# A change to a kernel

A Trainium2 kernel in Tile. Each change is traced through the code before it is run; then its result is given, and at the end why.

## The inputs

From the reference program:

~~~python
D_MODEL = 1024
BATCH = 1
SEQ = 128
DEPTH = 1
DEC_BATCH = 1
DEC_SEQ = 512
PAST_LEN = 256
GRID_W = 64
ML_HEADS = 4
ML_HEAD_DIM = D_MODEL // ML_HEADS
ML_WIDTH = ML_HEADS * ML_HEAD_DIM
DA_HEADS = 8
DA_HEAD_DIM = D_MODEL // (2 * DA_HEADS)
DA_V_DIM = 2 * DA_HEAD_DIM
DA_QK_WIDTH = 2 * DA_HEADS * DA_HEAD_DIM
DA_WIDTH = DA_HEADS * DA_V_DIM
D_FF = 2816
N_MOD = 9
N_GATE_COLS = 4 * ML_HEADS
CHUNK = 128
Q_BLOCK = 128
ROPE_BASE = 10000.0
EPS = 1e-6
IN_SIZES = (ML_WIDTH, ML_WIDTH, ML_WIDTH, ML_WIDTH, N_GATE_COLS,
            DA_QK_WIDTH, DA_QK_WIDTH, DA_WIDTH, D_MODEL, D_MODEL)
D_IN = 4 * ML_WIDTH + N_GATE_COLS + 2 * DA_QK_WIDTH + DA_WIDTH + 2 * D_MODEL
kernel_name = 'diffusion_hybrid_mlstm_diffattn_step'
~~~

The reference program's inputs, by name, type and shape:

~~~text
x_prompt: float32 [1, 128, 1024]
x_sample: float32 [1, 512, 1024]
c: float32 [1, 1024]
cache_k: float32 [1, 1, 256, 8, 2, 64]
cache_v: float32 [1, 1, 256, 8, 128]
state_C: float32 [1, 1, 2, 4, 256, 256]
state_n: float32 [1, 1, 2, 4, 256]
state_m: float32 [1, 1, 2, 4]
c_ctx: float32 [1024]
w_ada: float32 [1, 1024, 9216]
b_ada: float32 [1, 9216]
g_norm: float32 [1, 3, 1024]
ffn1_w1: float32 [1, 1024, 2816]
ffn1_w3: float32 [1, 1024, 2816]
ffn1_w2: float32 [1, 2816, 1024]
ffn2_w1: float32 [1, 1024, 2816]
ffn2_w3: float32 [1, 1024, 2816]
ffn2_w2: float32 [1, 2816, 1024]
w_in: float32 [1, 1024, 9232]
b_gate: float32 [1, 16]
g_qn: float32 [1, 64]
g_kn: float32 [1, 64]
lam_q1: float32 [1, 64]
lam_k1: float32 [1, 64]
lam_q2: float32 [1, 64]
lam_k2: float32 [1, 64]
g_sub: float32 [1, 128]
g_mh: float32 [1, 4, 256]
w_br_m: float32 [1, 1024, 1024]
w_br_d: float32 [1, 1024, 1024]
w_out: float32 [1, 1024, 1024]
~~~

## The kernel

This version passes the check below. Parts that the changes do not touch are left out, as marked.

~~~python
from contextlib import ExitStack, contextmanager
import concourse.bass as bass
import concourse.tile as tile
from concourse import mybir
from concourse._compat import with_exitstack
F32 = mybir.dt.float32
F32R = mybir.dt.float32r
BF16 = mybir.dt.bfloat16
AF = mybir.ActivationFunctionType
ALU = mybir.AluOpType
AX = mybir.AxisListType
PSUM = bass.MemoryType.PSUM
# ... lines 13 to 19 left out
KT = D // 128
# ... lines 21 to 26 left out
def tile_trunk(ctx: ExitStack, tc: tile.TileContext, a: dict):
# ... lines 28 to 68 left out
    rawp = ctx.enter_context(tc.tile_pool(name="raw", bufs=2))
    wp = ctx.enter_context(tc.tile_pool(name="wring", bufs=2))
# ... lines 71 to 73 left out
    def dma(out, in_):
        ins = nc.sync.dma_start(out=out, in_=in_)
        if in_order[0]:
            tc.keep_in_program_order(ins)
        return ins
    def load(pool, shape, src, **kw):
        t = pool.tile(shape, F32, **kw)
        dma(t, src)
        return t
    right = ExitStack()
    ntmp = right.enter_context(tc.tile_pool(name="ntmp", bufs=1, side="right"))
    def residual():
        stack = ExitStack()
        pool = stack.enter_context(tc.tile_pool(name="x1", bufs=1, side="right", reuse_waits="tile"))
# ... lines 88 to 108 left out
    def half(hf):
        return slice(hf * HALF, (hf + 1) * HALF)
    def load_raw(src):
        return load(rawp, [128, 2048], src, tag="raw", name="raw")
    def split_into(h, lo, src, raw=None):
        raw = load_raw(src) if raw is None else raw
# ... lines 115 to 117 left out
    def split_w(src, pool=None, tag="w", raw=None):
        p = pool or wp
        h = p.tile([128, 2048], F32R, tag=tag + "H", name="wH")
        lo = p.tile([128, 2048], F32R, tag=tag + "L", name="wL")
        return split_into(h, lo, src, raw)
    def mm3(ps, lh, ll, rh, rl, first, last):
        mm(ps, lh, rh, start=first, stop=False)
        mm(ps, lh, rl, start=False, stop=False)
        mm(ps, ll, rh, start=False, stop=last)
# ... lines 127 to 129 left out
        def tile(self, shape, dtype, tag, name):
            i = self.order.pop(0)
            self.order.append(i)
            return self.pool.tile(shape, dtype, tag=f"b{i}", name=name)
# ... lines 134 to 137 left out
    def rstd_of(pool, ss, inv_n, shape, tag, bufs=1, ytag=None, ybufs=1):
# ... lines 139 to 171 left out
            pool.tile([128, KT, T], F32R, tag="hH", name="hH"),
            pool.tile([128, KT, T], F32R, tag="hL", name="hL"),
# ... lines 174 to 190 left out
        return psum.tile([128, 512], F32, tag="mm", name="ps_f")[:, :HALF]
    class Granule:
        def __init__(self, nk, fetch):
            self.nk, self.fetch = nk, fetch
        def load(self):
            self.raw = rawp.tile([128, 2048], F32, tag="raw", name="raw")[:, : 512 * self.nk].rearrange("p (k n) -> p k n", n=256)
            self.loaded = self.fetch(self.raw)
            return self.loaded
        def two(self, pool, tag, n, bufs):
            return [pool.tile([128, n], F32R, tag=tag + c, name="w" + tag, bufs=bufs)[:, : n // 4 * self.nk] for c in "HL"]
        def parts(self, fp):
            nk, raw = self.nk, self.raw
            lo, hi = raw[:, :, 0:128], raw[:, :, 128:256]
# ... lines 204 to 245 left out
    class Winograd:
        begun = None
        def operand_sums(self, pair):
# ... lines 249 to 268 left out
            def low(i, r):
                kh, hf = places[i][0]
                ks = slice(2 * r, 2 * r + 2)
                next_of_vec(SS[i][:, 1, ks], a[r][kh][hf], SS[i][:, 0, ks].bitcast(F32), ALU.subtract)
# ... lines 273 to 277 left out
            def of(*todo):
# ... lines 279 to 290 left out
        def copy_of(self, p, tag, bufs=1, **kw):
# ... lines 292 to 434 left out
            def f(raw):
                n = b1 - b0
                for h in range(2):
                    ins = dma(raw[:, h * n : (h + 1) * n], self.w2[b0:b1, :, h, 256 * j : 256 * j + 256].rearrange("b p n -> p b n"))
                return ins.ins
# ... lines 440 to 630 left out
    class Columns:
        def __init__(self, n):
            self.todo, self.then, self.next, self.left = list(range(n)), {}, [], [8] * (n // 8)
        def place(self, n, csil, load, ahead=2):
            self.n, self.csil, self.load, self.ahead = n, csil, load, ahead
            self.fetch()
# ... lines 637 to 640 left out
        def tile(self, behind=None):
            self.n -= 1
            n, (raw, junk) = self.todo.pop(0), self.next.pop(0)
            ct = 16 + n
            with ExitStack() as st:
                if behind is not None:
                    st.enter_context(tc.issue_after(behind.ins))
                for v in range(2):
                    placed(vec.tensor_tensor_reduce(
                        out=junk, in0=raw, in1=self.csil[:, v, :], op0=ALU.mult, op1=ALU.add, scale=1.0, scalar=0.0,
                        accum_out=mod[:, ct, v : v + 1],
                    ))
            self.fetch()
            m = n // 8
            self.left[m] -= 1
            if self.left[m] == 0:
                j = slice(16 + 8 * m, 24 + 8 * m)
                tt(vec, mod[:, j, :], mod[:, j, :], b_ada[:, j, None].to_broadcast([128, 8, 2]), ALU.add)
                if m in self.then:
                    self.then[m]()
# ... lines 661 to 663 left out
    with ExitStack() as ph:
        fp = ph.enter_context(tc.tile_pool(name="ffn1", bufs=1))
        psum = Banks(ph.enter_context(tc.tile_pool(name="ps1", bufs=1, space=PSUM)))
# ... lines 667 to 674 left out
        class Opening:
# ... lines 676 to 678 left out
            def load(self, k):
                self.raw[k] = load(fp, [128, 2048], a["w_ada_k"][k], tag=("s1", "s2", "s4", "SO")[k % 4], name="raw_a")
# ... lines 681 to 746 left out
            def norm(self, hf, d):
                c0 = hf * HALF
                h, lo = hs.hh(d, hf)
# ... lines 750 to 758 left out
        raws = [rawp.tile([128, 2048], F32, tag="raw", name="raw") for _ in range(2)]
# ... lines 760 to 771 left out
        def step(ps, k, hf, between=None):
            h, lo = hs.hh(k, hf)
# ... lines 774 to 790 left out
        psum.order = [4, 5, 6]
# ... lines 792 to 815 left out
        psum.order = [0, 1, 2, 3, 4, 5, 6, 7]
        first = acc()
        psum.order = [4, 5, 6]
# ... lines 819 to 857 left out
        psum.order = [4, 5, 6, 7, 0, 1, 2, 3]
        second = acc()
        w1 = [fp.tile([128, n], F32R, tag=tag, name="w" + tag, bufs=bufs) for tag, n, bufs in (("gA", 2048, 1), ("gB", 2048, 1))]
        for k in range(KT):
# ... lines 862 to 866 left out
            if k == 5:
# ... lines 868 to 870 left out
                for f in range(2):
                    hs.gate_plain(f, 0, (first[f, 0], first[f, 1]))
# ... lines 873 to 876 left out
        def whole_units(w, gate, order):
            for f, hf in order:
                p = acc_tile(psum)
                for k in range(KT):
                    mm3(p, w.w(0, k, f), w.w(1, k, f), *hs.hh(k, hf), k == 0, k == KT - 1)
# ... lines 882 to 897 left out
        def load_columns(src):
            raw = ada_p[0].tile([128, D], F32, tag="raw", name="raw_a", bufs=2)
            nc.gpsimd.dma_start(out=raw, in_=src)
            return raw, ada_p[1]
        ada = ExitStack()
        ada_p = []
        def begin_columns():
            with tc.issue_after(hs.work[1][0].split_at):
                fourth()
            x_stack.close()
            pool = ada.enter_context(tc.tile_pool(name="ada", bufs=1, side="right", reuse_waits="tile"))
            csil = pool.tile([128, 2, D], F32, name="csil")
            dma(csil, a["c_rows"].partition_broadcast(128))
# ... lines 911 to 913 left out
            columns.place(11, csil, load_columns)
        box = {}
        places = []
        def add_pair(g):
            ps = slice(2 * g, 2 * g + 2)
# ... lines 919 to 922 left out
        def freed():
                t = hp.tile([128, 2, 2, 4, HALF], F32, tag="hL", name="ada").rearrange("p a b c n -> p (a b c n)")
                raws[:] = [t[:, :D], t[:, D : 2 * D]]
                junks[0] = t[:, 2 * D : 2 * D + D // 2].bitcast(BF16)
                columns.place(4, places[0], load_columns_down)
        def modulation(i, at):
            adds(i, at)
            if i < 20:
# ... lines 931 to 934 left out
                elif at and i == 18:
                    csil = fp.tile([128, 2, D], F32, tag="gB", name="csil")
                    places.append(csil)
                    dma(csil, csil_dram.partition_broadcast(128))
                    ada.close()
                    box["x"] = residual()
            elif at or 20 < i < 24 or i >= 28:
                if (i, at) == (20, 1):
# ... lines 943 to 946 left out
                    raws.insert(0, raws.pop())
                    junks[:] = [g[:, 2 * D :].bitcast(BF16)]
                    columns.place(9, places[0], load_columns_down, 4)
                for _ in range(TILES.get((i, at), 0)):
                    columns.tile(hs.at_vec)
        raws, junks = [], []
        def load_columns_down(src):
            raws.append(raws.pop(0))
            nc.gpsimd.dma_start(out=raws[0], in_=src)
# ... lines 956 to 960 left out
        def to_mixing(d, hf):
# ... lines 962 to 964 left out
            if d % 2:
                dma(x_dram[:, d - 1 : d + 1, half(hf)], box["x"][1][:, d - 1 : d + 1, half(hf)])
# ... lines 967 to 969 left out
        def norm2(psum, hf):
            rs = stats[hf].rstd(psum)
            xa, (hH, hL), shift = box["x"][1], hh2, m_of(3)
            for g in range(4):
                xs = xa[:, 2 * g : 2 * g + 2, half(hf)]
                tt(vec, xs, xs, rs[:, None, :].to_broadcast([128, 2, HALF]), ALU.mult)
                for d in (2 * g, 2 * g + 1):
                    for s0, s1, j in SEGS[hf]:
                        xd, sc, sh = xa[:, d, s0:s1], scale[:, 1, d, j : j + 1], shift[:, d, j : j + 1]
                        act(hH[:, d, s0:s1], xd, AF.Identity, scale=sc, bias=sh)
# ... lines 980 to 983 left out
                ins = tt(vec, hL[:, 2 * g : 2 * g + 2, half(hf)], xs, hH[:, 2 * g : 2 * g + 2, half(hf)].bitcast(F32), ALU.subtract)
# ... lines 985 to 991 left out
    hH, hL = hh2
    def tok_unit(psum, w, i, evac):
        wh, wl = w
        p = psum.tile([128, 512], F32, tag="mm", name="ps_t")
        p = p[:, :256]
        tok = slice(i * 128, (i + 1) * 128)
        for k in range(KT):
            mm3(p, hH[:, k, tok], hL[:, k, tok], wh[:, k * 256 : (k + 1) * 256], wl[:, k * 256 : (k + 1) * 256], k == 0, k == KT - 1)
        evac(p, i)
    def tok_group(psum, jobs, between):
        ps = [psum.tile([128, 512], F32, tag="mm", name="ps_t")[:, :256] for _ in jobs]
        for k in range(KT):
            for ((wh, wl), i, _), p in zip(jobs, ps):
                tok = slice(i * 128, (i + 1) * 128)
                mm3(p, hH[:, k, tok], hL[:, k, tok], wh[:, k * 256 : (k + 1) * 256], wl[:, k * 256 : (k + 1) * 256], k == 0, k == KT - 1)
            between(k)
        for (_, i, evac), p in zip(jobs, ps):
            evac(p, i)
    def feat_unit(psum, w, mt, hf, evac, z=None):
        cs = half(hf)
# ... lines 1012 to 1015 left out
        evac(p, mt, hf)
    def feat_step(p, w, mt, cs, z, k):
        wh, wl = w
        zH, zL = z[k] if z else (hH[:, k], hL[:, k])
        col = k * 256 + mt * 128
        mm3(p, wh[:, col : col + 128], wl[:, col : col + 128], zH[:, cs], zL[:, cs], k == 0, k == KT - 1)
    class Fill:
        def __init__(self):
            self.q = []
# ... lines 1025 to 1037 stand in the diff
        def low(self):
            if self.lows:
                self.lows.pop(0)()
                return True
        def prefetch(self, i):
            self.high(i)
# ... lines 1044 to 1068 stand in the diff
            for _ in range(n):
                self.one()
        def pace(self, us, slots):
            self.due, self.rate = 0.0, us / slots
        def slot(self, least=1, weight=1.0):
            self.due += self.rate * weight
            while self.q and (least > 0 or self.due > 1.4):
                self.one()
                least -= 1
        def drain(self, keep=0):
            while len(self.q) > keep:
# ... lines 1080 to 1085 stand in the diff
        ]
    aT_dram = dp.tile([128, KT, T], F32, name="aT_dram")
    zT_dram = dp.tile([128, KT, T], F32, name="zT_dram")
    v_dram = dp.tile([4, 128, 5, 256], F32, name="v_dram")
    o_dram = dp.tile([128, KT, T], F32, name="o_dram")
    gm_dram = dp.tile([128, KT, T], F32, name="gm_dram")
# ... lines 1092 to 1097 left out
    mix = ctx.enter_context(ExitStack())
    gq_p = mix.enter_context(tc.tile_pool(name="mlgate", bufs=1))
    ident = load(gq_p, [128, 128], a["ident"], name="ident")
    identr = gq_p.tile([128, 128], F32R, name="identr")
    vec.tensor_copy(identr, ident)
    cols = gq_p.tile([128, 5, 4, 8], F32, name="cols")
# ... lines 1104 to 1111 stand in the diff
        wgH = wide_p.tile([128, KT, 128], F32R, tag="BH", name="wgH", bufs=2)
        wgL = wide_p.tile([128, KT, 128], F32R, tag="BL", name="wgL", bufs=2)
        act(wgH, raw, AF.Copy)
        tt(vec, wgL, raw, wgH.bitcast(F32), ALU.subtract)
        ps = ps_s.tile([128, 1536], F32, tag="sc", name="ps_g")
        def step(hf, k):
            cs = half(hf)
            mm3(ps[:, 512 * hf : 512 * hf + HALF], wgH[:, k, :], wgL[:, k, :], hH[:, k, cs], hL[:, k, cs], k == 0, k == KT - 1)
        return ps, step
    def gate_rows(gt, ps):
# ... lines 1122 to 1126 left out
        for hf in range(2):
            cs = half(hf)
# ... lines 1129 to 1151 left out
        for d0, fl in ((0, False), (32, True)):
            r = slice(d0, d0 + 4)
# ... lines 1154 to 1160 left out
        for t, srcs in ((Ml, M), (bl, b)):
            vec.tensor_copy(t[0:32], srcs[0:32, 127::128])
            vec.tensor_copy(t[32:64], srcs[32:64, 0::128])
# ... lines 1164 to 1196 left out
    def gate_cols():
        j, Q = Q_at[0]
        for i0, n in ((0, 4), (4, 1)):
            p = psum.tile([128, 4, 128], F32, tag="mm", name="ps_c")
            for i in range(n):
                tr(p[:, i, :], Q[:, (i0 + i) * 128 : (i0 + i + 1) * 128], ident)
            vec.tensor_copy(
                cols[:, i0 : i0 + n, 2 * j : 2 * j + 2, :].rearrange("p i q (d h) -> p i (q d) h", d=2),
# ... lines 1205 to 1213 stand in the diff
        sq = rope_place("q")
        act(sq, raw, AF.Square)
        ss = rope_p[0].tile([128, 20], F32, tag="ss", name="ss", bufs=2)
        vec.tensor_reduce(out=ss, in_=sq.rearrange("p t (g d) -> p (t g) d", d=64), axis=AX.X, op=ALU.add)
        rs = rstd_of(rope_p[0], ss, 1.0 / 64, [128, 20], "qk")
# ... lines 1219 to 1234 left out
    def project_q(pr, now=lambda f: f()):
        def make():
            q_tok[pr] = t = (ap if pr % 2 else qk).tile([128, 5, 256], F32, tag="qtok", name="q_tok")
            def evac(p, i):
                act(t[:, i, :], p, AF.Copy)
                if i == 4:
                    now(lambda: qk_norm_rope(t, tabs[0]))
            return evac
        return a["w_dq"][pr], make
    def project_k(pr, now=lambda f: f()):
        def make():
            t = (ap if pr % 2 else qk).tile([128, 5, 256], F32, tag="ktok", name="k_tok")
            k_tok[pr] = t
            def evac(p, i):
                act(t[:, i, :], p, AF.Copy)
                def whole():
                    qk_norm_rope(t, tabs[1])
                    nc.sync.dma_start(out=a["new_k"][:, pr * 256 : (pr + 1) * 256], in_=t[:, 4, :])
                if i == 4:
                    now(whole)
            return evac
        return a["w_dk"][pr], make
    def project_v(pr):
        def make():
            v_tok[pr] = t = ap.tile([128, 7, 256], F32, tag="vtok", name="v_tok", bufs=2)
            nc.sync.dma_start(out=t[:, 4:6, :], in_=a["cache_v"][:, :, pr * 256 : (pr + 1) * 256])
            def evac(p, i):
                act(t[:, i if i < 4 else 6, :], p, AF.Copy)
                if i == 4:
                    nc.sync.dma_start(out=a["new_v"][:, pr * 256 : (pr + 1) * 256], in_=t[:, 6, :])
            return evac
        return a["w_dv"][pr], make
    class Head:
        def __init__(self, hd):
            self.hd = hd
            self.pr, self.h = divmod(hd, 2)
# ... lines 1271 to 1274 left out
        def pack_queries(self):
            hs = slice(self.h * 128, (self.h + 1) * 128)
            qv = q_tok[self.pr][:, :, hs].rearrange("p t (c d) -> p t c d", c=2)
# ... lines 1278 to 1280 left out
        def pack_keys(self):
            hs = slice(self.h * 128, (self.h + 1) * 128)
            kv = self.kv = k_tok[self.pr][:, :, hs].rearrange("p t (c d) -> p t c d", c=2)
# ... lines 1284 to 1286 left out
        def turn_features(self, pk, dst, key, ev):
            for i0, n in ((0, 2), (2, 2), (4, 1)):
# ... lines 1289 to 1293 left out
                o = 768 if key and i0 == 4 else i0 * 128
                ev(dst[:, :, o : o + n * 128].rearrange("p c (i t) -> p c i t", i=n), p[:, :, :n, :].bitcast(F32))
        def queries(self):
# ... lines 1297 to 1304 left out
            ck = load(ap, [128, 2, 256], a["cache_kd"][:, self.hd], tag="asq", name="ck")
# ... lines 1306 to 1312 left out
        def scores(self, qi):
            s = ps_s.tile([128, 1536], F32, tag="sc", name="sc")
            qs = slice(qi * 128, (qi + 1) * 128)
            qT, kH, kL = self.qT, self.kH, self.kL
            for c in range(2):
                if qi < 4:
# ... lines 1319 to 1326 left out
            if qi < 4:
# ... lines 1328 to 1332 left out
            self.s[qi] = sv, 768 if qi < 4 else 128, mn, sm, rc
        def soft(self, qi):
            sv, w, mn, sm, rc = self.s[qi]
            p0 = ap.tile([128, 768], F32, tag="p0", name="p0", bufs=2)
            p1 = ap.tile([128, 768], F32, tag="p1", name="p1")
            for c, p in enumerate((p0, p1)):
                self.exp = act(p[:, :w], sv[:, c, :], AF.Exp, bias=mn[:, c : c + 1], scale=-1.0, accum_out=sm[:, c : c + 1])
            self.s[qi] = p0, p1, w, sm, rc
        def mix(self, qi):
            p0, p1, w, sm, rc = self.s[qi]
# ... lines 1343 to 1346 left out
            self.s[qi] = (p0, rc)
        def turn(self, qi):
            p0, rc = self.s[qi]
            nk = 6 if qi < 4 else 1
# ... lines 1351 to 1357 left out
            self.s[qi] = (wT, rc)
        def values(self, qi):
            wT, rc = self.s.pop(qi)
            nk = 6 if qi < 4 else 1
            p = psum.tile([128, 512], F32, tag="mm", name="ps_o")
            p = p[:, :128]
            for k in range(nk):
                kk = k if qi < 4 else 6
                mm(p, wT[:, k, :], v_tok[self.pr][:, kk, self.h * 128 : (self.h + 1) * 128], start=k == 0, stop=k == nk - 1)
            ts(self.ao[:, qi, :], p, rc[:, 0:1], ALU.mult)
# ... lines 1368 to 1375 left out
        def finish(self):
# ... lines 1377 to 1381 left out
                act(aT[:, i0 * 128 : (i0 + n) * 128], p.rearrange("p a b -> p (a b)")[:, : n * 128], AF.Copy, scale=gs[0])
            nc.sync.dma_start(out=aT_dram[:, self.hd, :], in_=aT)
    def gate_evac(dst, g, pool):
        def f(p, mt, hf):
            t = pool().tile([128, HALF], F32, tag="stage", name="stage", bufs=2)
            act(t, p, AF.Copy)
# ... lines 1388 to 1396 stand in the diff
    def pairs(tag, name):
        return [pair(tag, i, name) for i in range(4)]
    def load_columns_raw(src):
        t = rawp.tile([128, 2048], F32, tag="raw", name="raw_a")
        dma(t[:, :D], src)
        return t[:, :D], t[:, D : D + D // 2].bitcast(BF16)
    mqT, mkT = {}, {}
    def load_queries(h):
        mqT[h] = pair("q", h, "mqT")
        nc.sync.dma_start(out=mqT[h], in_=mq_dram[:, 2 * h : 2 * h + 2, :])
    def load_keys(h):
        mkT[h] = pair("k", h, "mkT")
        nc.sync.dma_start(out=mkT[h], in_=mk_dram[:, 2 * h : 2 * h + 2, :])
    def v_evac(h):
        def f(p, i):
            t = ap.tile([128, HALF], F32, tag="stage", name="stage", bufs=2)
            act(t[:, 0:256], p, AF.Copy)
            nc.sync.dma_start(out=v_dram[h][:, i, :], in_=t[:, 0:256])
        return f
    def feature(src, evac):
        fill.granule(src, lambda: feat_units(psum, evac()))
    def token(project):
        src, make = project
# ... lines 1420 to 1437 stand in the diff
        def __init__(self, kh, hf):
            self.k0, self.cs = 4 * kh, half(hf)
        def __getitem__(self, at):
            return (hH, hL)[at[1]][:, self.k0 + at[2], self.cs]
    class Gates(Winograd):
        at_sigmoid = None
        def __init__(self, fp, tmp, psum):
# ... lines 1445 to 1447 left out
            qk = [(a[n], dst, h, f) for h in range(4) for n, dst, f in (("w_mq", mq_dram, self.query), ("w_mk", mk_dram, self.plain))]
            o = [(a["w_mo"], o_dram, h, self.opening) for h in range(4)]
            self.work = []
            for src, dst, g, f in gate[:5] + qk[:3] + o[:1] + qk[3:5] + o[1:2] + qk[5:7] + o[2:3] + qk[7:] + o[3:] + gate[5:]:
                gr = Granule(4, lambda raw, src=src[g]: dma(raw, src))
                if f == self.query:
                    gr.scaled = dict(scale=0.0625)
                self.work.append([gr, lambda i: self.ops[i], self.done(dst, g, f), lambda i: None])
        def place_of_fourth(self):
            return self.fp.tile([128, 2, 4, HALF], F32R, tag="s6", name="S")
        def plain(self, t, p, u):
            if u is None:
# ... lines 1460 to 1462 left out
        def query(self, t, p, u):
            if u is None:
# ... lines 1465 to 1467 left out
        def opening(self, t, p, u):
            if self.at_sigmoid is None:
                with tc.issue_after(at_rope[0].ins):
                    tc.keep_in_program_order(nc.scalar.preload_act_table_set("sigmoid_and_others"))
            if u is not None:
# ... lines 1473 to 1475 left out
        def done(self, dst, g, out):
            def f(mt, hf, p, u):
                t = self.tmp.tile([128, HALF], F32, tag=("nsq", "nt")[mt], name="g_out", bufs=2)
                out(t, p, u)
                nc.sync.dma_start(out=dst[:, 2 * g + mt, half(hf)], in_=t)
            return f
    ropes, tabs, nlam, gs, rope_p = [], [], [None], [None], [None]
    wide = ExitStack()
    wide_p = wide.enter_context(tc.tile_pool(name="wide", bufs=1))
    G = Gates(wide_p, ntmp, psum)
    (src_q, e_q), (src_k, e_k) = project_q(0, ropes.append), project_k(0, ropes.append)
# ... lines 1487 to 1498 left out
    heads = [Head(hd) for hd in range(8)]
    gates = ExitStack()
    tok_group(psum, [(w_q, i, e_q) for i in (2, 3, 4)], lambda k: None)
# ... lines 1502 to 1506 left out
    x_stack.close()
    tok_group(psum, [(w_k, i, e_k) for i in (2, 3, 4)], lambda k: None)
# ... lines 1509 to 1512 left out
    def tables():
        tab0 = rope_p[0].tile([128, 4, 4, 64], F32, tag="pk", name="tab0", bufs=2)
        cosT, sinT, lamv = tab0[:, 0], tab0[:, 1], tab0[:, 2]
        g_q, g_k = (load(qk, [128, 64], a[n].partition_broadcast(128), name=n) for n in ("g_qn", "g_kn"))
# ... lines 1517 to 1520 left out
        gs[0] = load(qk, [128, 1], a["g_sub"], name="gs")
        ts(gs[0], gs[0], 1.0 - LAM_INIT, ALU.mult)
        ldot = qk.tile([128, 2], F32, name="ldot")
# ... lines 1524 to 1528 left out
        lexp = qk.tile([128, 2], F32, name="lexp")
        act(lexp, ldot, AF.Exp)
        nlam[0] = qk.tile([128, 1], F32, name="nlam")
        stt(nlam[0], lexp[:, 1:2], -LAM_INIT, lexp[:, 0:1], ALU.add, ALU.subtract)
        for nm, g in (("q", g_q), ("k", g_k)):
            A = qk.tile([128, 4, 64], F32, name="ropeA" + nm)
            B = qk.tile([128, 4, 64], F32, name="ropeB" + nm)
# ... lines 1536 to 1539 left out
            tabs.append((A, B, g))
    early = ExitStack()
    rope_p[0] = early.enter_context(tc.tile_pool(name="early", bufs=1, side="right", reuse_waits="tile"))
    def between(i, at):
# ... lines 1544 to 1546 left out
        elif (i, at) == (4, 1):
            early.close()
            pool = ada.enter_context(tc.tile_pool(name="adag", bufs=1, side="right", reuse_waits="tile"))
# ... lines 1550 to 1552 left out
            columns.place(len(IN_GATES), csil, load_columns)
        elif (i, at) == (len(G.work) - 2, 0):
            fill.q[0][3] = load_raw(fill.q[0][0])
        elif (i, at) == (len(G.work) - 1, 1):
            natural_log_exp()
            fill.prefetch(0)
        if (i, at) in IN_GATES:
            columns.tile(G.at_vec)
    IN_GATES = [(i, 1) for i in range(5, 17)]
    ada = ExitStack()
    G.products(G.work, between, narrow=2)
# ... lines 1564 to 1569 stand in the diff
    heads[0].pack()
    fill.units(3)
    heads[0].queries()
    fill.units(2)
    heads[0].keys(0)
    fill.units(2)
# ... lines 1576 to 1579 left out
    fill.units(2)
    fill.eager = False
    ROWS = {(0, 0): 1, (1, 0): 1, (1, 1): 1, (2, 0): 2}
    def aside(hd, qi, part):
        if hd == 0:
            for _ in range(ROWS.get((qi, part), 0)):
                next(rows, None)
        if part == 0:
            with written():
                fill.low()
        if part == 1 and hd == 1 and qi in (1, 2):
            gate_load(qi - 1)
        if part == 0 and hd == 1 and qi in (2, 3):
            gate_cols()
    one = (1, 0)
    UNITS = {hd: (one,) * 5 + ((1, 1, 1),) for hd in range(7)}
    UNITS[5] = UNITS[6] = (one,) * 5 + ((1, 1, 0),)
    UNITS[7] = (one,) * 4 + ((0, 0), (0, 0))
    late = None
    for hd in range(8):
        H = heads[hd]
        for qi in range(5):
            n = UNITS[hd][qi]
            with written():
                H.scores(qi)
                if qi > 0:
                    H.turn(qi - 1)
                H.soft(qi)
            aside(hd, qi, 0)
            fill.units(n[0])
            with written():
                H.mix(qi)
            if late is not None:
                late()
                late = None
            if qi > 0:
                with written():
                    H.values(qi - 1)
            if qi == 3 and hd < 7:
                with written():
                    heads[hd + 1].pack()
# ... lines 1621 to 1628 stand in the diff
        n = UNITS[hd][-1]
        with written():
            H.turn(4)
        if hd < 7:
            N = heads[hd + 1]
            N.queries()
            fill.units(n[0])
# ... lines 1636 to 1639 left out
            fill.units(n[1])
            N.keys(1)
            with written():
                fill.ahead()
            fill.units(n[2])
            late = H.finish
        else:
            fill.eager = True
            fill.units(1)
            H.values(4)
            H.finish_norm()
            fill.drain(2)
# ... lines 1652 to 1658 stand in the diff
    ada_p = ada.enter_context(tc.tile_pool(name="ada2", bufs=1, side="right"))
    mp = ml.enter_context(tc.tile_pool(name="ml", bufs=1, reuse_waits="tile"))
    psum = ml.enter_context(tc.tile_pool(name="ps3", bufs=8, space=PSUM, reuse_waits="tile"))
    mask = load(mp, [128, 2, 128], a["mask"], name="mask")
    fill.pace(0.6, 1)
    class Memory:
# ... lines 1665 to 1667 left out
        def load(self, fetch=nc.sync.dma_start):
            h = self.h
            self.P = mp.tile([128, 5, 2, 128], F32, tag="P", name="P", bufs=2)
            self.va = mp.tile([128, 5, 258], F32, tag="va", name="va", bufs=2)
            for d in range(2):
                fetch(
                    out=self.P[:, :, d, :], in_=nm_dram[32 * d + h].partition_broadcast(128).rearrange("p (c t) -> p c t", c=5)
                )
            fetch(out=self.va[:, :, 0:256], in_=v_dram[h])
            vec.memset(self.va[:, :, 256:257], 1.0)
            vec.memset(self.va[:, :, 257:258], 0.0)
            with ExitStack() as st:
              if h == 1:
                st.enter_context(tc.issue_after(mem[0].at_P.ins))
              for d in range(2):
                tt(vec, self.P[:, :, d, :], self.P[:, :, d, :], mask[:, d, None, :].to_broadcast([128, 5, 128]), ALU.add)
            self.ktok = mp.tile([128, 5, 256], F32, tag="ktok", name="mktok", bufs=2)
            self.hs = mp.tile([128, 5, 256], F32, tag="hs", name="hs", bufs=2)
        def load_c(self):
            self.C = [load(mp, [128, 2, 258], a["c_aug"][d, self.h], tag=f"C{d}", name="C", bufs=2) for d in range(2)]
        def prep(self, i):
            h = self.h
            q, k = mqT[h], mkT[h]
            tok = slice(i * 128, (i + 1) * 128)
            p = psum.tile([128, 512], F32, tag="mm", name="ps_k")
            for dt in range(2):
                tr(p[:, dt * 128 : (dt + 1) * 128], k[:, dt, tok], ident)
# ... lines 1695 to 1697 left out
            for dt in range(2):
                mm(p, k[:, dt, tok], q[:, dt, tok], start=dt == 0, stop=dt == 1)
# ... lines 1700 to 1702 left out
        def cell(self, i, d, accumulate, inter, update):
            h = self.h
            hd = 4 * d + h
# ... lines 1706 to 1709 left out
            tok = slice(i * 128, (i + 1) * 128)
            num = p1
            if inter:
                p2 = psum.tile([128, 512], F32, tag="mm", name="ps_n2")
                p2 = p2[:, :258]
                for dt in range(2):
                    mm(p2, mqT[h][:, dt, tok], C[:, dt, :], start=dt == 0, stop=dt == 1)
                num = mp.tile([128, 258], F32, tag="num", name="num", bufs=3)
                self.nums.append(act(num, p2, AF.Copy, scale=cols[:, i, 2, hd : hd + 1]))
                tt(vec, num, p1, num, ALU.add)
            if update:
                wv_ = mp.tile([128, 258], F32, tag="wv", name="wv", bufs=2)
                act(wv_, va[:, i, :], AF.Copy, scale=cols[:, i, 1, hd : hd + 1])
# ... lines 1723 to 1739 left out
            ts(den, num[:, 256:257], cols[:, i, 3, hd : hd + 1], ALU.max)
# ... lines 1741 to 1756 left out
        def finish(self, i):
# ... lines 1758 to 1762 left out
            tok = slice(i * 128, (i + 1) * 128)
            tt(vec, so[:, :, tok], p[:, 0:256].rearrange("p (a b) -> p a b", a=2), so[:, :, tok], ALU.mult)
            if self.h == 3:
                for dt in range(2):
                    z = zHL[6 + dt]
                    act(z[0][:, tok], so[:, dt, tok], AF.Copy)
                    tt(vec, z[1][:, tok], so[:, dt, tok], z[0][:, tok].bitcast(F32), ALU.subtract)
            elif i == 4:
                nc.sync.dma_start(out=zT_dram[:, 2 * self.h : 2 * self.h + 2, :], in_=so)
    def split_part(src, dst):
        act(dst[:, 0], src, AF.Copy)
        tt(vec, dst[:, 1], src, dst[:, 0].bitcast(F32), ALU.subtract)
        return dst[:, 0], dst[:, 1]
    aHL = []
    def attended():
        k = len(aHL)
        if k % 3 == 0:
            attended.raw = load(rawp, [128, min(3, KT - k), T], aT_dram[:, k : min(k + 3, KT), :], tag="raw", name="a_raw")
        if k < 4:
            t = in_pools["k"].tile([128, 2, T], F32R, tag=f"k{k}", name="aHL")
# ... lines 1783 to 1785 left out
        aHL.append(split_part(attended.raw[:, k % 3], t))
    mem = [Memory(h) for h in range(4)]
    in_order[0] = True
    mem[0].load(dma)
    mem[0].load_c()
    csil2 = ada_p.tile([128, 2, D], F32, name="csil")
# ... lines 1792 to 1797 stand in the diff
    for i in range(5):
        mem[0].prep(i)
        fill.slot(0, 0.5)
    for h in range(4):
        m = mem[h]
        later = [[] for _ in range(10)]
        if h < 3:
            mem[h + 1].load()
            for i in range(5):
                later[3 + i].append(lambda i=i: mem[h + 1].prep(i))
        if h > 0:
            for i in range(5):
                later[4 + i].append(lambda i=i: mem[h - 1].finish(i))
        if h == 3:
            for k in range(KT):
                later[2 + k].append(attended)
        later[9].append(m.gate)
        steps = [(s, 0, s >= 2, True, s < 3) if d == 0 else (3 - s, 1, s >= 2, True, s < 3) for s in range(4) for d in range(2)]
        steps += [(4, d, d == 1, False, True) for d in range(2)]
        for n, (st, then) in enumerate(zip(steps, later)):
# ... lines 1818 to 1822 left out
            fill.slot(0)
        m.stats()
    fill.drain()
# ... lines 1826 to 1829 left out
    def gate_of(src, g, mt, hf, **kw):
        if (mt, hf) == (0, 0):
            sig[0] = kw.pop("pool").tile([128, 2, T], F32, name="sig", **kw)
            nc.sync.dma_start(out=sig[0], in_=src[:, 2 * g : 2 * g + 2, :])
            act(sig[0], sig[0], AF.Sigmoid)
        return sig[0][:, mt, half(hf)]
    def d_evac(g):
        def f(p, mt, hf):
            t = gate_of(gd_dram, g, mt, hf, pool=mp, tag=("ktok", "P", "va", "hs")[g], bufs=2)
            ml_vec[0] = tt(vec, y1[g][:, mt, half(hf)], p, t, ALU.mult)
        return f
    ml_vec = [None]
    for g in range(4):
        fill.granule(a["w_brd"][g], feat_units(psum, d_evac(g), aHL))
    for i in range(5):
        with ExitStack() as st:
            if i == 0:
                st.enter_context(tc.issue_after(mem[3].nums[-2].ins))
            fill.one()
        mem[3].finish(i)
    for k in range(6):
        if k % 3 == 0:
            raw = load(rawp, [128, 3, T], zT_dram[:, k : k + 3, :], tag="raw", name="z_raw")
# ... lines 1853 to 1855 left out
    def load_columns_so(src):
        turn.append(turn.pop(0))
        t = mp.tile([128, 2, T], F32, tag=turn[0], name="raw_a", bufs=1 + (turn[0] == "ktok")).rearrange("p a t -> p (a t)")[:, :D]
        nc.gpsimd.dma_start(out=t, in_=src)
        return t, junk
    junk = mp.tile([128, 2, 258], F32, tag="N", name="junk", bufs=1).rearrange("p a n -> p (a n)")[:, : D // 2].bitcast(BF16)
    columns.place(5, csil2, load_columns_so, 2)
    for k in range(11):
        fill.one()
        if k % 2 == 0 and columns.n:
            columns.tile(ml_vec[0])
    ml.close()
    mix.close()
    psum = Banks(ctx.enter_context(tc.tile_pool(name="ps4", bufs=1, space=PSUM, reuse_waits="tile")))
    tmp = ctx.enter_context(tc.tile_pool(name="tmp", bufs=1))
    out = ExitStack()
    zp = out.enter_context(tc.tile_pool(name="yy", bufs=1))
    x_pairs = [pair("k", i, "x") for i in range(2)]
    with tc.tile_pool(name="gate", bufs=1, reuse_waits="tile") as gp:
        junk = gp.tile([128, D], BF16, name="junk")
        turn = [2, 3]
        def load_columns_pair(src):
            turn.append(turn.pop(0))
            raw = pair("k", turn[0], "raw_a").rearrange("p a t -> p (a t)")[:, :D]
            nc.gpsimd.dma_start(out=raw, in_=src)
            return raw, junk
        columns.place(7, csil2, load_columns_pair, 2)
        yH, yL = hh_tiles(zp)
        yHL = [(yH[:, k], yL[:, k]) for k in range(KT)]
        def m_evac(g):
            def f(p, mt, hf):
                cs = half(hf)
                t = gp.tile([128, HALF], F32, tag="ym", name="ym", bufs=3)
                tt(vec, t, p, gate_of(gm_dram, g, mt, hf, pool=gp, tag="sig", bufs=2), ALU.mult)
                ml_vec[0] = tt(vec, t, t, y1[g][:, mt, cs], ALU.add)
                d = 2 * g + mt
                act(yH[:, d, cs], t, AF.Copy)
                tt(vec, yL[:, d, cs], t, yH[:, d, cs].bitcast(F32), ALU.subtract)
            return f
        for g in range(4):
            fill.granule(a["w_brm"][g], feat_units(psum, m_evac(g), zHL))
        for g in range(2):
            nc.sync.dma_start(out=x_pairs[g], in_=x_dram[:, 2 * g : 2 * g + 2, :])
        fill.units(2)
        while fill.q:
            fill.units(2)
            if columns.n:
                columns.tile(ml_vec[0])
                if not columns.n:
                    x_pairs += [pair("k", i, "x") for i in range(2, 4)]
                    for g in range(2, 4):
                        nc.sync.dma_start(out=x_pairs[g], in_=x_dram[:, 2 * g : 2 * g + 2, :])
    ada.close()
    x = [x_pairs[d // 2][:, d % 2, :] for d in range(KT)]
    fp = out.enter_context(tc.tile_pool(name="out", bufs=1))
    class Halves:
        def __init__(self, lo, hi):
            self.t = (lo, hi)
# ... lines 1914 to 1918 left out
    W.append(split_w(a["w_out"][2], fp, "w2"))
    raw = load_raw(a["w_out"][3])
    t = [in_pools["q"].tile([128, 1024], F32R, tag=f"q{i}", name="wo") for i in range(4)]
# ... lines 1922 to 1925 left out
    W.append((Halves(t[0], t[1]), Halves(t[2], t[3])))
# ... lines 1927 to 1930 left out
    def out_units(hf):
        def evac(p, mt, hf):
            d = 2 * g + mt
            add_residual(x, p, d, hf, m5)
            nc.sync.dma_start(out=x2_dram[:, d, half(hf)], in_=x[d][:, half(hf)])
            st[hf].add(d)
        for g in range(4):
            for mt in range(2):
                feat_unit(psum, W[g], mt, hf, evac, yHL)
                if hf == 1 and (g, mt) == (0, 1):
                    normed(0)
    def normed(hf):
# ... lines 1943 to 1947 left out
        for g in range(4):
            xs = x_pairs[g][:, :, half(hf)]
# ... lines 1950 to 1965 left out
    hs.fp = ctx.enter_context(tc.tile_pool(name="ffn2", bufs=1, reuse_waits="tile"))
# ... lines 1967 to 1988 left out
        raw = pair("k", 2, "raw_a").rearrange("p a t -> p (a t)")[:, :D]
# ... lines 1990 to 2017 left out
def lay_out(inputs):
# ... lines 2019 to 2047 left out
    at = 0
# ... lines 2049 to 2085 left out
    tok = np.arange(512)
# ... lines 2087 to 2125 left out
~~~

## The check

Each version is built for the chip and then run in the instruction-level simulator with its race detector on. The run must end, and the outputs must be finite and agree with the reference within bounds. A version can fail by a data race, a semaphore race, a deadlock, NaN or inf, wrong values, a read of memory that it has not written, or a refusal by the build. The simulator fills memory that was never written with NaN and refuses most reads of bytes that still belong to an earlier tile. Tile gives a tile its slot at its first write; tiles of one tag take their slots in the order in which the code first writes them, while other ready work may be reordered; a deadlock over slots is found when the kernel is built.

## Change 1, to the kernel above

~~~diff
--- before.py
+++ after.py
@@ -1025,13 +1025,31 @@
             self.due = self.rate = 0.0
             self.eager = True
             self.lows = []
+            self.spare, self.since = None, 0
         def granule(self, src, units):
             self.q.append([src, units, None, None])
+        def pair(self, srcs, units):
+            for half in range(2):
+                self.q.append([(srcs, half), units if half else None, None, None])
+        def load(self, src):
+            if not isinstance(src, tuple):
+                return load_raw(src)
+            raw = rawp.tile([128, 2048], F32, tag="raw", name="raw")
+            srcs, h = src
+            for g in range(2):
+                dma(raw.rearrange("p (k n) -> p k n", n=512)[:, :, 256 * g : 256 * g + 256], srcs[g][:, 4 * h : 4 * h + 4, :])
+            return raw
+        def place(self, i):
+            self.since += 1
+            if self.spare is not None and self.since > 2 and i + 2 < len(self.q):
+                self.since = 0
+                return [self.spare.tile([128, 2048], F32R, tag="x" + t, name="w" + t) for t in "HL"]
+            return [wp.tile([128, 2048], F32R, tag="w" + t, name="w" + t) for t in "HL"]
         def high(self, i):
             if i < len(self.q) and self.q[i][2] is None:
                 g = self.q[i]
-                raw = load_raw(g[0]) if g[3] is None else g[3]
-                g[2] = h, lo = [wp.tile([128, 2048], F32R, tag="w" + t, name="w" + t) for t in "HL"]
+                raw = self.load(g[0]) if g[3] is None else g[3]
+                g[2] = h, lo = self.place(i)
                 act(h, raw, AF.Copy)
                 self.lows.append(lambda: tt(vec, lo, raw, h.bitcast(F32), ALU.subtract))
                 return True
@@ -1044,25 +1062,35 @@
             while i == 0 and self.low():
                 pass
         def ahead(self):
-            for i in range(2):
+            n = 2 + (self.spare is not None) + (len(self.q) > 1 and self.q[0][1] is None and callable(self.q[1][1]) is False and len(self.q[1][1]) == 1)
+            for i in range(n):
                 if self.high(i):
                     break
-            if len(self.q) > 2 and self.q[2][3] is None:
-                self.q[2][3] = load_raw(self.q[2][0])
+            if sum(g[2] is None and g[3] is not None for g in self.q) < 2:
+                for g in self.q[: n + 2]:
+                    if g[2] is None and g[3] is None:
+                        g[3] = self.load(g[0])
+                        break
         def one(self):
             if not self.q:
                 return
-            g = self.q[0]
+            first = self.q[0]
+            wide = first[1] is None
+            g = self.q[1] if wide else first
+            if callable(g[1]):
+                g[1] = g[1]()
             self.prefetch(0)
+            if wide and len(g[1]) % 2:
+                self.high(1)
+                while self.low():
+                    pass
             if self.eager:
                 self.prefetch(1)
                 self.low()
-            if callable(g[1]):
-                g[1] = g[1]()
             cost, f = g[1].pop(0)
-            f(g[2])
+            f((first[2], g[2]) if wide else g[2])
             if not g[1]:
-                self.q.pop(0)
+                del self.q[: 1 + wide]
             self.due -= cost
             return cost
         def units(self, n):
@@ -1080,6 +1108,21 @@
                 self.one()
     def tok_units(psum, evac):
         return [(2.6, lambda w, i=i: tok_unit(psum, w, i, evac)) for i in range(5)]
+    def wide_units(psum, evacs):
+        at = [None]
+        def half_unit(ws, i, h):
+            if h == 0:
+                at[0] = wide_ps[0].tile([128, 512], F32, tag="wide", name="ps_t")
+            p = at[0]
+            tok = slice(i * 128, (i + 1) * 128)
+            wh, wl = ws[h]
+            for k in range(4):
+                c, kk = slice(512 * k, 512 * k + 512), 4 * h + k
+                mm3(p, hH[:, kk, tok], hL[:, kk, tok], wh[:, c], wl[:, c], kk == 0, kk == KT - 1)
+            if h:
+                for j, evac in enumerate(evacs):
+                    evac(p[:, 256 * j : 256 * j + 256], i)
+        return [(2.8, lambda ws, i=i, h=h: half_unit(ws, i, h)) for i in range(5) for h in range(2)]
     def feat_units(psum, evac, z=None):
         return [
             (3.3, lambda w, mt=mt, hf=hf: feat_unit(psum, w, mt, hf, evac, z)) for mt in range(2) for hf in range(2)
@@ -1104,8 +1147,9 @@
     decay = gq_p.tile([128, 64, 5], F32, name="decay")
     att = ExitStack()
     qk = att.enter_context(tc.tile_pool(name="qk", bufs=1))
-    psum = att.enter_context(tc.tile_pool(name="ps2", bufs=5, space=PSUM))
     ps_s = att.enter_context(tc.tile_pool(name="ps2s", bufs=1, space=PSUM))
+    banks, wide_ps = ExitStack(), []
+    psum = banks.enter_context(tc.tile_pool(name="ps2", bufs=5, space=PSUM))
     fill = Fill()
     def gate_products():
         raw = load(rawp, [128, KT, 128], a["w_g"], tag="raw", name="wg_raw")
@@ -1205,9 +1249,9 @@
                 p[:, :n].rearrange("p i (b c) -> p i b c", c=32)[:, :, :, 0:4],
             )
     def rope_place(of):
-        if not in_pools:
+        if not late_p:
             return rope_p[0].tile([128, 5, 256], F32, tag="pk", name="rope", bufs=2)
-        return pair("k", "qk".index(of), "rope").rearrange("p a b -> p (a b)").rearrange("p (t n) -> p t n", t=5)
+        return late_p[0].tile([128, 5, 256], F32, tag="rope", name="rope")
     at_rope = [None]
     def qk_norm_rope(raw, tab):
         A, B, g = tab
@@ -1388,9 +1432,11 @@
             nc.sync.dma_start(out=dst[:, 2 * g + mt, half(hf)], in_=t)
         return f
     in_pools = {}
+    late_p = []
     def begin_pools():
         gates.close()
-        in_pools["k"] = ctx.enter_context(tc.tile_pool(name="mlk", bufs=1, side="right"))
+        late_p.append(att.enter_context(tc.tile_pool(name="late", bufs=1, reuse_waits="tile")))
+        fill.spare = late_p[0]
     queries_of = ExitStack()
     def pair(tag, i, name):
         return in_pools[tag].tile([128, 2, T], F32, tag=f"{tag}{i}", name=name)
@@ -1420,18 +1466,24 @@
         fill.granule(src, lambda: tok_units(psum, make()))
     def values_of(h):
         token((a["w_mv"][h], lambda: v_evac(h)))
+    def wide(*projects):
+        fill.pair([src for src, _ in projects], lambda: wide_units(psum, [make() for _, make in projects]))
     def projections(pr):
-        token(project_k(pr))
-        token(project_q(pr))
+        wide(project_k(pr), project_q(pr))
+    def memory_values(h):
+        return a["w_mv"][h], lambda: v_evac(h)
     def gate_unit(src, dst, g, pool):
         feature(src[g], lambda: gate_evac(dst, g, pool))
     attention, memory = (lambda: ap), (lambda: mp)
     token(project_v(0))
-    for pr in range(1, 4):
-        projections(pr)
-        token(project_v(pr))
-    for h in range(4):
-        values_of(h)
+    projections(1)
+    token(project_v(1))
+    projections(2)
+    token(project_v(2))
+    projections(3)
+    wide(project_v(3), memory_values(0))
+    wide(memory_values(1), memory_values(2))
+    values_of(3)
     gate_unit(a["w_gm"], gm_dram, 3, memory)
     gate_unit(a["w_gd"], gd_dram, 3, memory)
     class Of:
@@ -1564,6 +1616,9 @@
     wide.close()
     ada.close()
     right.close()
+    banks.close()
+    psum = att.enter_context(tc.tile_pool(name="ps2m", bufs=4, space=PSUM, reuse_waits="tile"))
+    wide_ps.append(att.enter_context(tc.tile_pool(name="ps2w", bufs=1, space=PSUM, reuse_waits="tile")))
     ap = att.enter_context(tc.tile_pool(name="att", bufs=1, reuse_waits="tile"))
     rope_p[0] = ap
     gt = gates.enter_context(tc.tile_pool(name="gates", bufs=1))
@@ -1621,8 +1676,6 @@
             aside(hd, qi, 1)
             if (hd, qi) == (0, 2):
                 begin_pools()
-            elif hd == 6 and qi < 4:
-                load_keys(qi)
             fill.units(n[1])
             with written():
                 fill.ahead()
@@ -1652,7 +1705,10 @@
             with written():
                 H.finish()
     att.close()
+    fill.spare = None
+    in_pools["k"] = ctx.enter_context(tc.tile_pool(name="mlk", bufs=1, side="right", reuse_waits="tile"))
     in_pools["q"] = queries_of.enter_context(tc.tile_pool(name="mlq", bufs=1, side="right", reuse_waits="tile"))
+    load_keys(0)
     load_queries(0)
     ml = ExitStack()
     ada = ExitStack()
@@ -1792,6 +1848,7 @@
     dma(csil2, csil_dram.partition_broadcast(128))
     in_order[0] = False
     for h in range(1, 4):
+        load_keys(h)
         load_queries(h)
     with written():
         fill.units(3)
~~~

### Trace

1. The diff, in order.
 - `Fill` gains `spare`, `since`, `pair`, `load` and `place`. A pair is two queue entries, and `high` splits into a `wp` tile (tags `wH`, `wL`) or a spare tile (`xH`, `xL`).
 - `ahead` looks `n` entries deep instead of 2 and keeps up to two raw tiles pending. `one` handles pairs.
 - `wide_units` makes ten half units, two over each PSUM tile, tag `wide`.
 - PSUM: `ps2s` opens first, then `ps2` (5 banks). Later `banks.close()`, then `ps2m` (4) and `ps2w` (1).
 - `rope_place` uses the tag `rope` in `late_p`. `begin_pools` opens `late` instead of `mlk`.
 - The queue is rebuilt with pairs. `mlk` opens after `att.close()`, and `load_keys` moves there.

2. PSUM. `ps2s` holds [128, 1536] F32, 6144 bytes, 3 banks. 3 + 5 = 8 before the switch and 3 + 4 + 1 = 8 after it. `tok_group` needs three tiles and runs before the switch. The lambdas in `token` and `feature` read `psum` when they are called, so those in `token` get `ps2m`. Eight banks in both phases.

3. The wide accumulation. Is the group broken over two units? Unit h=0 runs kk 0..3 with `first` only at kk=0; unit h=1 runs kk 4..7 with `last` at kk=7. The output is 512 fp32, one bank, and no other tile lives there. The Trainium skill's PSUM page says a first matmul clears the bits of its own bank only, so matmuls in other banks in between are harmless. Columns 256*j go to evac j, and `load` puts source g at 256*g of each k. The two agree.

4. Does the second half exist when it is read? At 10 units left the length is even and only `ws[0]` is read, after `prefetch(0)`. At 9 it is odd, so `high(1)` runs and all `lows` are flushed before `f`. Each h=1 unit therefore reads a full split. That closes. The 3-D slice `srcs[g][:, 4*h:4*h+4, :]` depends on `lay_out`, which is left out.

5. Token tiles. Units add up as before: a pair takes 10, two tokens took 10. `v_tok[3]` is now complete at unit 55 instead of 50. The printed units before the head loop are 3+2+2+2 = 9, plus x in lines 1576-1579. Heads 0 to 4 give 8 each, heads 5 and 6 give 7 each, so head 5 ends at 56+x. Head 6 reads `v_tok[3]` after that. The k3/q3 tiles start at unit 36, in head 3, after head 3 was packed during head 2. Both orders hold.

6. Moved keys. `load_keys(0)` and `load_keys(h)` come before `prep` and read `mk_dram`, written in G. The late pool needs 2*8192 + 5120 = 21504 bytes where `mlk` took 4*5120 = 20480; the total is not formable here. `rope` has one buffer where there were two tiles. The second use is in lines 1219-1234, left out, so it stays open.

7. The weight slots. Number the queue: g0 v0; g1,g2 pair 1; g3 v1; g4,g5 pair 2; g6 v2; g7,g8 pair 3; g9,g10 (v3, mv0); g11,g12 (mv1, mv2); g13 mv3; g14 gm; g15 gd. `wp` has `bufs=2`, the spare one buffer.
 Before `begin_pools` g0, g1, g2 are placed and `since` is 3. At (0, 2) `ahead` has n = 3 and q = [g1, g2, g3, ...]. `high(2)` places g3: since 4 > 2, 2 + 2 < 15, so the spare, and `since` is 0. (For g3 to be earlier, the length must reach 1 by (0, 1), that is 14 units by then, x = 3.)
 Then g4 wp, g5 wp, g6 spare, g7 wp, g8 wp, g9 spare, g10 wp, g11 wp, g12 spare, g13 wp, g14 wp. A window of three always fits: g7 takes g4's slot, g13 takes g10's.

8. Is the early fourth look safe? When `len(self.q[1][1]) == 1`, only an h=1 unit remains, which does not read the first half. With q = [g11, g12, g13, g14, g15], g14 takes g11's slot, already done with. Closed.

9. What happens to g15? Its turn would be the spare, but `place` asks `i + 2 < len(self.q)`. With q = [g13, g14, g15] and i = 2 that is 4 < 3, false, so it falls to `wp`. Both `wp` slots then hold g13 and g14, and the spare left by g12 stands empty.
 Does `ahead` reach i = 2 there? `fill.spare` is still set until after `att.close()`, so n = 3. With x = 2, head 6 ends at 65 units and its last `ahead` places g14. Head 7, qi 0, runs unit 66; its `ahead` calls `high(2)`, with g13 having four units to go. With x = 0 the pair ends at head 7, qi 1, and that `ahead` places g15 with all five units of g13 ahead.
 The old `ahead` stopped at `range(2)` and never took a third slot.

10. Can reordering rescue it? `act(h, raw, AF.Copy)` for g15 needs g13 or g14 released, after matmuls that come later in the code. The call is under `with written():`, as is `H.soft(qi)`; the body of `written` is left out, but its name and the `keep_in_program_order` call in `dma` point to fixed order. If so, the next exps on ScalarE stand behind this copy. `turn` and `values` need those exps, and their tiles of tag `mm` are first written before the `ps_t` tiles of g13's later units. Those units cannot run, so g13 is never released: a cycle.

11. Weighing. Accumulation, pair reads and token reuse close. The third `wp` tile taken while two are live follows from the printed counts; the cycle needs program order from `written`, and the phase needs x below 3. The single `rope` buffer would fail in the same way. The expected failure is a slot deadlock found at the build, with some doubt from the unseen lines.

Verdict before the run: it deadlocks (chance of passing: 36 in 100).

### Result

The version deadlocked.

~~~text
DeadlockException: Deadlock detected!
Tile wH_10889 (needed by I-10891, InstActivation from kernel.py::44) is waiting for a slot of tag 'wH' (without tag= or offset=, a tile's tag is its name) of pool 'wring' (bufs=2); all of that tag's slots are held by wH_10391, wH_10827.
Tile a_raw_12531 (needed by I-12532, InstDMACopy from kernel.py::75) is waiting for a slot of tag 'raw' of pool 'raw' (bufs=2); all of that tag's slots are held by a_raw_12416, raw_10394.
Tile aHL_12418 (needed by I-12419, InstActivation from kernel.py::44) is waiting for a slot of tag 'k0' of pool 'mlk' (bufs=1); all of that tag's slots are held by mkT_11193.
Tile aHL_12471 (needed by I-12472, InstActivation from kernel.py::44) is waiting for a slot of tag 'k1' of pool 'mlk' (bufs=1); all of that tag's slots are held by mkT_11225.
Tile aHL_12501 (needed by I-12502, InstActivation from kernel.py::44) is waiting for a slot of tag 'k2' of pool 'mlk' (bufs=1); all of that tag's slots are held by mkT_11229.
If the tiles on a line above must be live at the same time, raise bufs= for their tag or give some of them another tag.
  line 2180, in kernel: build(nc, {k: v.shape for k, v in o.items()})
  line 2165, in build: with tile.TileContext(nc, schedule_with_timeline_sim=True) as tc:
~~~

## Trying a fix

Steps 9 and 10 found this. The waiting wH_10889 would be g15's tile, and the 'wring' holders wH_10391 and wH_10827 those of g13 and g14; raw_10394 is likely g15's raw. The third look must stop where `place` can no longer give the spare.

~~~diff
--- before.py
+++ after.py
@@ -1063,5 +1063,5 @@
                 pass
         def ahead(self):
-            n = 2 + (self.spare is not None) + (len(self.q) > 1 and self.q[0][1] is None and callable(self.q[1][1]) is False and len(self.q[1][1]) == 1)
+            n = 2 + (self.spare is not None and len(self.q) > 4) + (len(self.q) > 1 and self.q[0][1] is None and callable(self.q[1][1]) is False and len(self.q[1][1]) == 1)
             for i in range(n):
                 if self.high(i):
~~~

With three entries left, `ahead` looks at g13 and g14 only, so g15 is split after g13 is done, as before the change. With five entries left the looks stay as they were, and the spare rotation is unchanged. No tile is added. The risk is a race or wrong value that the deadlock hid, in the wide layout or the moved key loads; the single rope buffer is absent from the list of waiting tiles. Chance of passing: 77 in 100.

The patched version passed the check.

The run confirms that stopping the third look at the tail clears the build, and that no second fault shows in the simulator; the patched version was not run on a chip. It does not confirm x or the left-out `written`. The patch cures the fault for the check. It gives up only an early split of g15; `place` itself still counts calls, and a limit on live tiles there would be the other place to mend.

## Why change 1 failed

The rule that decides the case is the slot rule: tiles of one tag are first written in code order, and a slot frees only after the last use of its tile. A tile that waits for a slot is a deadlock only when a use that would free the slot comes to wait behind it; the lines that would show this in full, with the body of `written`, are left out. `place` chooses by the counter `since` and the queue length, and never asks which tiles are still unread. In the earlier kernel `range(2)` in `ahead` matched the two slots of `wp`.

On a chip. The build stops while the instructions are being ordered, so no program exists and nothing reaches a chip.

The trace in hindsight. Steps 7 and 9 decided it: the hand run of `place` led to a third `wp` tile requested with two live, under the tag that the message names. Step 7's "A window of three always fits" is too wide: it holds for the list there, which ends at g14, but g13, g14, g15 is a window with three `wp` tiles, as step 9 then found. That the waiting tile is g15's is not in the message, but the patch takes away only that early look, and the build then passes. Steps 9 and 10 rested on the unprinted units x and the left-out body of `written`; the runs settle that a cycle existed, not its exact members. Step 6's doubt over the single `rope` buffer is settled for the simulator: the patched version leaves that line unchanged and passes. Read as a forecast, step 11's sentence that this buffer "would fail in the same way" is therefore false.

To carry over. When a prefetch is made to look further ahead over a ring of slots, count the tiles still unread at each request, at the tail of the queue too, and check that the choice of ring and the depth of the look agree with what is live, not only with a call counter. A request beyond the slots may wait safely, as long as nothing that the freeing uses need is ordered behind it.
